# A change to a kernel

A Trainium2 kernel in Tile for eight cores. Each change is traced through the code before it is run; then its result is given, and at the end why.

## The inputs

From the reference program:

~~~python
D_MODEL = 1024
BATCH = 1
SEQ = 1024
DEPTH = 1
HEAD_DIM = 64
BRANCH_WIDTH = D_MODEL // 2
A_GROUPS = ((128, 1), (512, 4), (2048, 16))
A_HEADS = BRANCH_WIDTH // HEAD_DIM
B_HEADS = BRANCH_WIDTH // HEAD_DIM
B_KV_HEADS = B_HEADS // 4
M_HEADS = 4
M_HEAD_DIM = BRANCH_WIDTH // M_HEADS
N_MEM = 256
GRID_W = 64
ROPE_THETA = 10000.0
Q_BLOCK = 128
NORM_EPS = 1e-6
NEG_INF = -1e30
N_BRANCHES = 3
A_QKV = 3 * len(A_GROUPS) * A_HEADS * HEAD_DIM
B_Q = B_HEADS * HEAD_DIM
B_KV = B_KV_HEADS * HEAD_DIM
M_Q = M_HEADS * M_HEAD_DIM
SPLIT_SIZES = (A_QKV, B_Q, B_KV, B_KV, M_Q, BRANCH_WIDTH, BRANCH_WIDTH, BRANCH_WIDTH, N_BRANCHES * D_MODEL)
IN_WIDTH = A_QKV + B_Q + 2 * B_KV + M_Q + 3 * BRANCH_WIDTH + N_BRANCHES * D_MODEL
kernel_name = 'hybrid_dilated_axial_memory_block'
_drawn_inputs = setup_float32
def setup_float32(seed: int = 0) -> dict:
    key = jax.random.key(0)
    ks = jax.random.split(key, 16)
    nrm = jax.random.normal
    f32 = jnp.float32
    return {
        'x': nrm(ks[0], (BATCH, SEQ, D_MODEL), f32),
        'mem': nrm(ks[1], (BATCH, N_MEM, D_MODEL), f32),
        'g_pre': 1.0 + 0.05 * nrm(ks[2], (DEPTH, D_MODEL), f32),
        'w_in': nrm(ks[3], (DEPTH, D_MODEL, IN_WIDTH), f32) * D_MODEL ** -0.5,
        'b_merge': 0.1 * nrm(ks[4], (DEPTH, N_BRANCHES * D_MODEL), f32),
        'q_norm': 1.0 + 0.05 * nrm(ks[5], (DEPTH, HEAD_DIM), f32),
        'k_norm': 1.0 + 0.05 * nrm(ks[6], (DEPTH, HEAD_DIM), f32),
        'g_mem': 1.0 + 0.05 * nrm(ks[7], (DEPTH, D_MODEL), f32),
        'w_mem_kv': nrm(ks[8], (DEPTH, D_MODEL, 2 * M_Q), f32) * D_MODEL ** -0.5,
        'w_br_a': nrm(ks[9], (DEPTH, BRANCH_WIDTH, D_MODEL), f32) * BRANCH_WIDTH ** -0.5,
        'w_br_b': nrm(ks[10], (DEPTH, BRANCH_WIDTH, D_MODEL), f32) * BRANCH_WIDTH ** -0.5,
        'w_br_m': nrm(ks[11], (DEPTH, BRANCH_WIDTH, D_MODEL), f32) * BRANCH_WIDTH ** -0.5,
        'w_out': nrm(ks[12], (DEPTH, D_MODEL, D_MODEL), f32) * D_MODEL ** -0.5,
        'g_post': 1.0 + 0.05 * nrm(ks[13], (DEPTH, D_MODEL), f32),
    }
def setup_float32(seed=0):
    import zlib
    import numpy as np
    out = dict(_drawn_inputs(seed))
    spreads = {}
    factors = {'q_norm': 10.486, 'k_norm': 3.782, 'g_mem': 8.0, 'w_br_a': 5.11}
    for name, (base, spread) in spreads.items():
        noise = np.random.default_rng([zlib.crc32(name.encode()), seed]).standard_normal(out[name].shape)
        drawn = base * np.exp(spread * noise) if base else spread * noise
        out[name] = __import__('jax').numpy.asarray(drawn.astype(out[name].dtype))
    for name, factor in factors.items():
        out[name] = (out[name] * factor).astype(out[name].dtype)
    return out
def setup_inputs():
    return {k: jnp.asarray(v).astype(jnp.bfloat16) for k, v in setup_float32(0).items()}
~~~

## The kernel

This version passes the check below.

~~~python
import numpy as np
import ml_dtypes
import concourse.bass as bass
from concourse import mybir
from concourse.libnrt import PhysicalAddress
from concourse.replica_groups import get_dma_mask_from_physical, logical_to_physical_core_id
BF = mybir.dt.bfloat16
F32 = mybir.dt.float32
ACTF = mybir.ActivationFunctionType
ALU = mybir.AluOpType
AX = mybir.AxisListType
NEG = -1e30
EPS = 1e-6
RG = [list(range(8))]
def input_shard_spec():
    return {}
def _tables():
    s = np.arange(1024).astype(np.float64)
    invA = 10000.0 ** (-np.arange(32) * 2.0 / 64)
    angA = s[None, :] * invA[:, None]
    cA = np.concatenate([np.cos(angA)] * 4, 0)
    sA = np.concatenate([-np.sin(angA), np.sin(angA)] * 2, 0)
    invB = 10000.0 ** (-np.arange(16) * 2.0 / 32)
    row, col = np.floor(s / 64), s % 64
    angB = np.concatenate([row[None] * invB[:, None], col[None] * invB[:, None]], 0)
    cB = np.concatenate([np.cos(angB)] * 4, 0)
    sB = np.concatenate([-np.sin(angB), np.sin(angB)] * 2, 0)
    ident = np.eye(128)
    rot = np.zeros((128, 128))
    for m in range(128):
        b, d = divmod(m, 64)
        rot[b * 64 + (d + 32) % 64, m] = 1.0
    ones64 = np.zeros((128, 128))
    ones64[:64, :64] = 1 / 64
    ones64[64:, 64:] = 1 / 64
    gp = np.zeros((128, 128))
    for m in range(128):
        blk, d = divmod(m, 64)
        b, a, c = d // 32, (d % 32) // 16, d % 16
        gp[blk * 64 + a * 32 + b * 16 + c, m] = 1.0
    gpr = gp @ rot
    p = np.arange(128)
    m0 = [np.where(np.abs(p[:, None] - (np.arange(256)[None] + o)) <= 64, 0.0, NEG) for o in (0, -64, -64, -128)]
    m1 = [np.where(np.abs(128 * h + p[:, None] - (64 * h + np.arange(192)[None])) <= 64, 0.0, NEG) for h in range(2)]
    e1 = [(p[:, None] == 32 * u + p[None] // 4).astype(float) for u in range(4)]
    e2 = [(p[:, None] == 64 * ((p[None] % 16) // 8) + 8 * t + p[None] // 16).astype(float) for t in range(8)]
    q1 = np.where(np.repeat(np.arange(4), 2)[None] == (p[:, None] % 4), 0.0, NEG)
    q1 = np.concatenate([q1] * 4, 1)
    q2 = np.where(np.arange(8)[None] == (p[:, None] % 8), 0.0, NEG)
    q2 = np.concatenate([q2] * 8, 1)
    f = lambda a: np.ascontiguousarray(np.concatenate(a, 1).astype(ml_dtypes.bfloat16))
    return f([ident, rot, ones64, gp, gpr]), f([cB, sB]), f([cA, sA]), f(m0 + m1 + e1 + e2 + [q1, q2])
def kernel(tc, ins, outs):
    nc = tc.nc
    tabs = [nc.inline_tensor(a, name=f"ctab{i}") for i, a in enumerate(_tables())]
    w_in = ins["w_in"][0]
    from contextlib import ExitStack
    with ExitStack() as ctx:
        cp = ctx.enter_context(tc.sbuf_pool(name="const", bufs=1))
        wk = ctx.enter_context(tc.sbuf_pool(name="work", bufs=2))
        ps = ctx.enter_context(tc.psum_pool(name="ps", bufs=2))
        pso = ctx.enter_context(tc.psum_pool(name="pso", bufs=1))
        pid = nc.partition_id()
        hm = pid // 2
        half = pid % 2
        kvh = pid // 4
        nc.scalar.preload_act_table_set("natural_log_exp_and_others")
        onesb = cp.tile([128, 128], BF, name="onesb")
        nc.vector.memset(onesb[:], 1.0)
        warm = cp.tile([128, 512], BF, name="warm", tag="r7")
        nc.vector.memset(warm[:].bitcast(F32), 0.0)
        pw = ps.tile([128, 512], F32, name="pw", tag="mm")
        for i in range(9):
            nc.tensor.matmul(pw[:], onesb[:], warm[:], start=True, stop=True)
        vec = cp.tile([40, 128], BF, name="vec")
        nc.scalar.dma_start(out=vec[0:8, :], in_=ins["g_pre"][0].rearrange("(k p) -> k p", p=128))
        nc.scalar.dma_start(out=vec[8:16, :], in_=ins["g_mem"][0].rearrange("(k p) -> k p", p=128))
        nc.scalar.dma_start(out=vec[16:40, :], in_=ins["b_merge"][0].rearrange("(k p) -> k p", p=128))
        gqk = cp.tile([128, 1], BF, name="gqk")
        nc.gpsimd.dma_start(out=gqk[0:64, :], in_=ins["q_norm"][0].rearrange("(p o) -> p o", o=1))
        nc.gpsimd.dma_start(out=gqk[64:128, :], in_=ins["k_norm"][0].rearrange("(p o) -> p o", o=1))
        kp = lambda ap: ap.rearrange("(k p) c -> p k c", p=128)
        wqkB = cp.tile([128, 8, 128], BF, name="wqkB", tag="r0")
        xall = cp.tile([128, 8, 1024], BF, name="xall", tag="xy")
        xt = [xall[:, T, :] for T in range(8)]
        cs = cp.tile([128, 640], BF, name="cs")
        for T in range(8):
            nc.sync.dma_start(out=xt[T], in_=ins["x"][0, T * 128:(T + 1) * 128, :])
            if T == 0:
                nc.sync.dma_start(out=cs[:], in_=tabs[0][:, :])
            if T == 3:
                nc.sync.dma_start(out=wqkB[:, :, 0:64], in_=kp(w_in[:, bass.ds(pid * 64 + 4608, 64)]))
                nc.sync.dma_start(out=wqkB[:, :, 64:128], in_=kp(w_in[:, bass.ds(kvh * 64 + 5120, 64)]))
        ident, rotm, ones64, gp, gpr = [cs[:, i * 128:(i + 1) * 128] for i in range(5)]
        cbB = cp.tile([128, 2048], BF, name="cbB", tag="r10")
        nc.sync.dma_start(out=cbB[:], in_=tabs[1][:, :])
        cB, sB = cbB[:, 0:1024], cbB[:, 1024:2048]
        wqA = cp.tile([128, 8, 3, 64], BF, name="wqA", tag="r1")
        wkA = cp.tile([128, 8, 3, 64], BF, name="wkA", tag="r2")
        for t, off in ((wqA, 0), (wkA, 1536)):
            for g in range(3):
                nc.sync.dma_start(out=t[:, :, g, :], in_=kp(w_in[:, bass.ds(pid * 64 + off + g * 512, 64)]))
        cbA = cp.tile([128, 2048], BF, name="cbA", tag="r9")
        nc.sync.dma_start(out=cbA[:], in_=tabs[2][:, :])
        cA, sA = cbA[:, 0:1024], cbA[:, 1024:2048]
        wv = cp.tile([128, 8, 4, 64], BF, name="wv", tag="r3")
        for i, off in enumerate((3072, None, 3584, 4096)):
            src = w_in[:, bass.ds(pid * 64 + off, 64)] if off is not None else w_in[:, bass.ds(kvh * 64 + 5248, 64)]
            nc.sync.dma_start(out=wv[:, :, i, :], in_=kp(src))
        cbM = cp.tile([128, 1024 + 384 + 1536 + 96], BF, name="cbM")
        nc.sync.dma_start(out=cbM[:], in_=tabs[3][:, :])
        mk0 = [cbM[:, i * 256:(i + 1) * 256] for i in range(4)]
        mk1 = [cbM[:, 1024 + i * 192:1024 + (i + 1) * 192] for i in range(2)]
        e1 = [cbM[:, 1408 + i * 128:1408 + (i + 1) * 128] for i in range(4)]
        e2 = [cbM[:, 1920 + i * 128:1920 + (i + 1) * 128] for i in range(8)]
        q12 = cbM[:, 2944:3040]
        mem2 = cp.tile([128, 2, 1024], BF, name="mem2", tag="r4")
        nc.sync.dma_start(out=mem2[:], in_=ins["mem"][0].rearrange("(i p) d -> p i d", p=128))
        wkm = cp.tile([128, 8, 2, 128], BF, name="wkm")
        w_mkv = ins["w_mem_kv"][0]
        for j in range(2):
            nc.sync.dma_start(out=wkm[:, :, j, :], in_=kp(w_mkv[:, bass.ds(hm * 128 + 512 * j, 128)]))
        wmq = cp.tile([128, 8, 128], BF, name="wmq")
        nc.sync.dma_start(out=wmq[:], in_=kp(w_in[:, bass.ds(hm * 128 + 5376, 128)]))
        NCH = 5
        wtiles = []
        xy2 = []
        def chunk_dma(i, t):
            if i < 9:
                nc.sync.dma_start(out=t, in_=kp(w_in[:, 5888 + 512 * i:5888 + 512 * (i + 1)]))
            elif i < 11:
                c = slice(512 * (i - 9), 512 * (i - 8))
                nc.sync.dma_start(out=t[0:64], in_=ins["w_br_a"][0].rearrange("(r p) c -> p r c", p=64)[:, :, c])
                nc.sync.dma_start(out=t[64:128], in_=ins["w_br_b"][0].rearrange("(r p) c -> p r c", p=64)[:, :, c])
            elif i == 11:
                nc.sync.dma_start(out=t.rearrange("p k c -> p (k c)").rearrange("p (k c) -> p k c", k=4), in_=kp(ins["w_br_m"][0]))
            else:
                c = slice(512 * (i - 12), 512 * (i - 11))
                nc.sync.dma_start(out=t, in_=kp(ins["w_out"][0][:, c]))
        def prefetch(n=1):
            for _ in range(n):
                i = len(wtiles)
                if i >= 14:
                    return
                if NCH <= i < NCH + 4:
                    j = i - NCH
                    if j % 2 == 0:
                        xy2.append(cp.tile([128, 2, 8, 512], BF, name="wxy", tag=("xy", "ht")[j // 2]))
                    t = xy2[j // 2][:, j % 2]
                else:
                    t = wk.tile([128, 8, 512], BF, name="wch", bufs=NCH)[:]
                chunk_dma(i, t)
                wtiles.append(t)
        epst = cp.tile([128, 1], F32, name="epst")
        nc.vector.memset(epst[:], EPS)
        onet = cp.tile([128, 1], F32, name="onet")
        nc.vector.memset(onet[:], 1.0)
        def rstd_of(ssq, n, tag, w=1):
            ln = wk.tile([128, w], F32, name="ln" + tag)
            nc.scalar.activation(ln[:], ssq, ACTF.Ln, bias=epst[:], scale=1.0 / n)
            r = wk.tile([128, w], F32, name="rs" + tag)
            nc.scalar.activation(r[:], ln[:], ACTF.Exp, scale=-0.5)
            return r
        def norm_rows(t, dve, tag):
            ssq = wk.tile([128, 1], F32, name="ssq" + tag, bufs=4)
            junk = wk.tile([128, 1024], BF, name="junk" + ("d" if dve else "a"), bufs=1)
            if dve:
                nc.vector.tensor_tensor_reduce(out=junk[:], in0=t, in1=t, scale=1.0, scalar=0.0,
                                               op0=ALU.mult, op1=ALU.add, accum_out=ssq[:])
            else:
                nc.scalar.activation(junk[:], t, ACTF.Square, accum_out=ssq[:])
            r = rstd_of(ssq[:], 1024, tag)
            nc.vector.tensor_scalar(out=t, in0=t, scalar1=r[:], scalar2=None, op0=ALU.mult)
            return t
        pvec = ps.tile([128, 40], BF, name="pvec", tag="st")
        nc.tensor.transpose(pvec[:], vec[:], ident[0:40, 0:40])
        vec32 = cp.tile([128, 40], F32, name="vec32")
        nc.vector.tensor_copy(vec32[:], pvec[:])
        gpre32, gmem32, bm32 = vec32[:, 0:8], vec32[:, 8:16], vec32[:, 16:40]
        wqkB2 = cp.tile([128, 8, 128], BF, name="wqkB2", tag="r7")
        for h in range(2):
            for b in range(2):
                nc.gpsimd.tensor_copy(
                    wqkB2[:, :, h * 64 + b * 32:h * 64 + b * 32 + 32].rearrange("p k (a c) -> p k a c", a=2),
                    wqkB[:, :, h * 64:(h + 1) * 64].rearrange("p k (a b c) -> p k b a c", a=2, b=2)[:, :, b])
        hT = cp.tile([128, 8, 1024], BF, name="hT", tag="ht")
        for hf in range(2):
            for k in range(8):
                pt = ps.tile([128, 512], BF, name="pt", tag=("mm", "s", "st")[k % 3])
                for i in range(4):
                    nc.tensor.transpose(pt[:, i * 128:(i + 1) * 128], xt[4 * hf + i][:, k * 128:(k + 1) * 128], ident)
                dst = hT[:, k, hf * 512:(hf + 1) * 512]
                if k % 2 == 0:
                    nc.vector.tensor_scalar(out=dst, in0=pt[:], scalar1=gpre32[:, k:k + 1], scalar2=None, op0=ALU.mult)
                else:
                    nc.scalar.activation(dst, pt[:], ACTF.Copy, scale=gpre32[:, k:k + 1])
        ssqx = cp.tile([128, 8], F32, name="ssqx")
        for T in range(8):
            junk = wk.tile([128, 1024], BF, name="junk" + "ad"[T % 2], bufs=1)
            if T % 2:
                nc.vector.tensor_tensor_reduce(out=junk[:], in0=xt[T], in1=xt[T], scale=1.0, scalar=0.0,
                                               op0=ALU.mult, op1=ALU.add, accum_out=ssqx[:, T:T + 1])
            else:
                nc.scalar.activation(junk[:], xt[T], ACTF.Square, accum_out=ssqx[:, T:T + 1])
        rsx = rstd_of(ssqx[:], 1024, "x", 8)
        xo = cp.tile([128, 1, 1024], BF, name="xo")
        nc.gpsimd.tensor_copy(xo[:], xall[:, bass.ds(pid, 1), :])
        rb = cp.tile([128, 1024], BF, name="rb")
        dgx = wk.tile([128, 8, 128], BF, name="dgx", tag="ropeqr")
        for T in range(8):
            nc.scalar.activation(dgx[:, T, :], ident, ACTF.Copy, scale=rsx[:, T:T + 1])
        for n in range(2):
            p = ps.tile([128, 512], F32, name="prb", tag="s")
            nc.tensor.matmul(p[:], onesb[:], dgx[:, 4 * n:4 * n + 4, :].rearrange("p t c -> p (t c)"), start=True, stop=True)
            nc.scalar.copy(rb[:, n * 512:(n + 1) * 512], p[:])
        hO = cp.tile([128, 8, 128], BF, name="hO")
        prefetch(NCH + 2)
        gpost = cp.tile([128, 1024], BF, name="gpost")
        nc.sync.dma_start(out=gpost[:], in_=ins["g_post"][0:1, :].broadcast_to([128, 1024]))
        def proj(wf, n0):
            p = ps.tile([128, 512], F32, name="pj", tag="mm")
            for k in range(8):
                nc.tensor.matmul(p[:], wf(k), hT[:, k, n0:n0 + 512], start=k == 0, stop=k == 7)
            return p
        gps = ps.tile([128, 2], F32, name="gps", tag="mm")
        nc.tensor.matmul(gps[:, 0:1], gp, gqk[:], start=True, stop=True, skip_group_check=True)
        nc.tensor.matmul(gps[:, 1:2], gpr, gqk[:], start=False, stop=True, skip_group_check=True)
        gq2 = cp.tile([128, 2], F32, name="gq2")
        nc.vector.tensor_copy(gq2[:], gps[:])
        nc.vector.tensor_scalar(out=cB, in0=cB, scalar1=gq2[:, 0:1], scalar2=None, op0=ALU.mult)
        nc.vector.tensor_scalar(out=sB, in0=sB, scalar1=gq2[:, 1:2], scalar2=None, op0=ALU.mult)
        ONE2 = float(np.array([0x3F803F80], np.uint32).view(np.float32)[0])
        QB = cp.tile([128, 1024], BF, name="QB")
        KB = cp.tile([128, 1024], BF, name="KB")
        QA = cp.tile([128, 3, 1024], BF, name="QA")
        KA = cp.tile([128, 3, 1024], BF, name="KA")
        for t in (KB, QB):
            nc.gpsimd.memset(t[64:128, :].bitcast(F32), 0.0)
        nc.gpsimd.memset(KB[64:65, :].bitcast(F32), ONE2)
        for t in (KA, QA):
            for g in range(3):
                nc.gpsimd.memset(t[64:128, g, :].bitcast(F32), 0.0)
        for g in range(3):
            nc.gpsimd.memset(KA[64:65, g, :].bitcast(F32), ONE2)
        QB2 = cp.tile([128, 1024], BF, name="QB2", tag="r5")
        KB2 = cp.tile([128, 1024], BF, name="KB2", tag="r8")
        def rope(wf, C, S, normed, dsts):
            q = wk.tile([128, 1024], BF, name="ropeq")
            qr = wk.tile([128, 1024], BF, name="ropeqr")
            if normed:
                sq = wk.tile([128, 1024], BF, name="sq", tag="junkd", bufs=1)
                lnt = wk.tile([128, 1024], F32, name="lnt", tag="f32t", bufs=1)
            for n in range(2):
                sl = slice(n * 512, (n + 1) * 512)
                p = proj(wf, n * 512)
                if normed:
                    nc.vector.tensor_mul(q[:, sl], p[:], rb[:, sl])
                    nc.scalar.activation(sq[:, sl], q[:, sl], ACTF.Square)
                else:
                    nc.scalar.copy(q[:, sl], p[:])
                pr = ps.tile([128, 512], F32, name="pr", tag="st")
                nc.tensor.matmul(pr[:], rotm, q[:, sl], start=True, stop=True)
                nc.scalar.copy(qr[:, sl], pr[:])
                if normed:
                    pm = ps.tile([128, 512], F32, name="pm", tag="st")
                    nc.tensor.matmul(pm[:], ones64, sq[:, sl], start=True, stop=True)
                    nc.scalar.activation(lnt[:, sl], pm[:], ACTF.Ln, bias=epst[:], scale=1.0)
            t1 = q
            nc.vector.tensor_mul(t1[:], q[:], C)
            nc.vector.tensor_mul(qr[:], qr[:], S)
            if normed:
                nc.vector.tensor_add(t1[:], t1[:], qr[:])
                rst = wk.tile([128, 1024], BF, name="rst", bufs=1)
                nc.scalar.activation(rst[:], lnt[:], ACTF.Exp, scale=-0.5)
                for d, h, e in dsts:
                    nc.vector.tensor_mul(d, t1[64 * h:64 * h + 64], rst[64 * h:64 * h + 64])
                for d, h, e in dsts:
                    nc.vector.tensor_copy(e, d)
            else:
                nc.vector.tensor_add(dsts[0], t1[0:64], qr[0:64])
                nc.gpsimd.tensor_add(dsts[1], t1[64:128], qr[64:128])
        rope(lambda k: wqkB2[:, k, :], cB, sB, True,
             ((QB[0:64, :], 0, QB2[64:128, :]), (KB[0:64, :], 1, KB2[64:128, :])))
        def m_row(m, dsts):
            for n in range(2):
                r = ps.tile([128, 512], F32, name="mrow", tag="s")
                for i in range(4):
                    T = 4 * n + i
                    nc.tensor.matmul(r[64:65, i * 128:(i + 1) * 128], m[:, T:T + 1], ident,
                                     start=i == 0, stop=True, skip_group_check=True)
                for g, dst in enumerate(dsts):
                    sl = slice(n * 512, (n + 1) * 512)
                    if g == 0:
                        nc.vector.tensor_copy(dst[:, sl], r[64:65, :])
                    else:
                        nc.scalar.copy(dst[:, sl], r[64:65, :])
        nc.vector.tensor_mul(cA, cA, rb[:])
        nc.vector.tensor_mul(sA, sA, rb[:])
        wqk2 = cp.tile([128, 8, 2, 64], BF, name="wqk2", tag="r6")
        nc.gpsimd.tensor_copy(wqk2[:, :, 0, :], wqA[:, :, 2, :])
        nc.gpsimd.tensor_copy(wqk2[:, :, 1, :], wkA[:, :, 2, :])
        rope(lambda k: wqA[:, k, 0:2, :], cA, sA, False, (QA[0:64, 0, :], QA[0:64, 1, :]))
        rope(lambda k: wkA[:, k, 0:2, :], cA, sA, False, (KA[0:64, 0, :], KA[0:64, 1, :]))
        rope(lambda k: wqk2[:, k, :, :], cA, sA, False, (QA[0:64, 2, :], KA[0:64, 2, :]))
        VA = cp.tile([128, 2, 8, 128], BF, name="VA")
        nc.gpsimd.memset(VA[:, :, :, 64:128], 1.0)
        VT = cp.tile([128, 1024], BF, name="VT", tag="r10")
        for n in range(2):
            sl = slice(n * 512, (n + 1) * 512)
            p = proj(lambda k: wv[:, k, 2:4, :], n * 512)
            nc.vector.tensor_mul(VT[:, sl], p[:], rb[:, sl])
        for g in (1, 2):
            pv = ps.tile([128, 8, 64], F32, name="pv0", tag="mm")
            for t in range(8):
                if g == 1:
                    o = (t // 2) + 512 * (t % 2)
                    nc.tensor.matmul(pv[:, t, :], VT[0:64, o:o + 509:4], ident[0:64, 0:64],
                                     start=t == 0, stop=True, skip_group_check=True)
                else:
                    for b in range(2):
                        nc.tensor.matmul(pv[64 * b:64 * b + 64, t, :], VT[64:128, t + 8 * b::16], ident[64:128, 64:128],
                                         start=t == 0, stop=True, skip_group_check=True)
            nc.scalar.copy(VA[:, g - 1, :, 0:64], pv[:])
        nc.gpsimd.tensor_mul(hO[:], hT[:, :, bass.ds(pid * 128, 128)],
                             rb[:, bass.ds(pid * 128, 128)].rearrange("p (o c) -> p o c", o=1).broadcast_to([128, 8, 128]))
        mB2 = cp.tile([128, 8, 2], F32, name="mB2")
        mB = cp.tile([128, 8], BF, name="mB")
        for T in range(0, 8, 2):
            for n in range(2):
                sl = slice(n * 512, (n + 1) * 512)
                if n:
                    so = pso.tile([128, 2, 512], F32, name="sBo", tag="o")
                    s0, s1 = so[:, 0, :], so[:, 1, :]
                else:
                    s0 = ps.tile([128, 512], F32, name="sB_", tag="s")[:]
                    s1 = ps.tile([128, 512], F32, name="sB_", tag="s")[:]
                nc.tensor.matmul(s0, QB[0:64, T * 128:(T + 1) * 128], KB[0:64, sl], start=True, stop=True)
                nc.tensor.matmul(s1, QB2[64:128, (T + 1) * 128:(T + 2) * 128], KB2[64:128, sl], start=True, stop=True)
                nc.vector.tensor_reduce(mB2[:, T, n:n + 1], s0, AX.X, ALU.max)
                nc.vector.tensor_reduce(mB2[:, T + 1, n:n + 1], s1, AX.X, ALU.max)
        nc.vector.tensor_reduce(mB[:], mB2[:], AX.X, ALU.max, negate=True)
        m_row(mB, [QB[64:65, :]])
        mkp = cp.tile([128, 1408], BF, name="mkp")
        nc.vector.tensor_scalar(out=mkp[:], in0=cbM[:, 0:1408], scalar1=-float(ml_dtypes.bfloat16(NEG)), scalar2=None, op0=ALU.add)
        w0 = [min(max(128 * t - 64, 0), 768) for t in range(8)]
        mi0 = [0] + [1] * 6 + [3]
        tl0 = lambda X, n, t: X[0:n, 0, t * 128:(t + 1) * 128]
        wn0 = lambda X, n, t: X[0:n, 0, w0[t]:w0[t] + 256]
        tl1 = lambda X, n, t: X[0:n, 1, (t // 2) + 512 * (t % 2):(t // 2) + 512 * (t % 2) + 509:4]
        wn1 = lambda X, n, t: X[0:n, 1, (t // 2) + 256 * (t % 2):(t // 2) + 256 * (t % 2) + 765:4]
        tl2 = lambda X, n, t, b: X[0:n, 2, t + 8 * b::16]
        m0 = cp.tile([128, 8], F32, name="m0")
        m1 = cp.tile([128, 8], F32, name="m1")
        jk = wk.tile([128, 256], BF, name="jk", bufs=1)
        for g, tl, wn, mk, w, mo in ((0, tl0, wn0, lambda t: mk0[mi0[t]], 256, m0), (1, tl1, wn1, lambda t: mk1[t % 2], 192, m1)):
            for tp in range(4):
                s = ps.tile([128, 2, 256], F32, name="sA0", tag="s")
                for i in range(2):
                    t = 2 * tp + i
                    nc.tensor.matmul(s[:, i, 0:w], tl(QA, 128, t), wn(KA, 128, t), start=i == 0, stop=True, skip_group_check=True)
                for i in range(2):
                    t = 2 * tp + i
                    nc.vector.tensor_tensor_reduce(out=jk[:, 0:w], in0=s[:, i, 0:w], in1=mk(t), scale=1.0,
                                                   scalar=-3e38, op0=ALU.add, op1=ALU.max, accum_out=mo[:, t:t + 1])
        s = ps.tile([128, 8, 64], F32, name="sA2", tag="s")
        for t in range(8):
            for b in range(2):
                nc.tensor.matmul(s[64 * b:64 * b + 64, t, :], tl2(QA, 128, t, b), tl2(KA, 128, t, b),
                                 start=t == 0, stop=True, skip_group_check=True)
        mb12 = cp.tile([128, 16], BF, name="mb12")
        nc.vector.tensor_copy(mb12[:, 0:8], m1[:])
        nc.vector.tensor_reduce(mb12[:, 8:16], s[:], AX.X, ALU.max)
        pq = ps.tile([128, 96], F32, name="pq", tag="s")
        for u in range(4):
            nc.tensor.matmul(pq[:, u * 8:(u + 1) * 8], e1[u], mb12[:, 0:8], start=u == 0, stop=True, skip_group_check=True)
        for t in range(8):
            nc.tensor.matmul(pq[:, 32 + t * 8:32 + (t + 1) * 8], e2[t], mb12[:, 8:16], start=False, stop=True, skip_group_check=True)
        pqm = cp.tile([128, 96], F32, name="pqm")
        nc.vector.tensor_add(pqm[:], pq[:], q12)
        mn = cp.tile([128, 2, 8], F32, name="mn")
        nc.vector.tensor_reduce(mn[:, 0, :].rearrange("p (h u) -> p h u", h=2),
                                pqm[:, 0:32].rearrange("p (u r h) -> p h u r", u=4, r=4), AX.X, ALU.max)
        nc.vector.tensor_reduce(mn[:, 1, :], pqm[:, 32:96].rearrange("p (t j) -> p t j", t=8), AX.X, ALU.max)
        mj = cp.tile([128, 8], F32, name="mj")
        nc.vector.tensor_max(mj[:], mn[:, 0, :], mn[:, 1, :])
        nc.vector.tensor_max(mj[:], mj[:], m0[:])
        mA = cp.tile([128, 8], BF, name="mA")
        nc.vector.tensor_scalar(out=mA[:], in0=mj[:], scalar1=-1.0, scalar2=None, op0=ALU.mult)
        m_row(mA, [QA[64:65, g, :] for g in range(3)])
        V0 = cp.tile([128, 8, 256], BF, name="V0")
        nc.gpsimd.memset(V0[:, :, 64:192], 1.0)
        for t in range(0, 8, 2):
            pv = ps.tile([128, 2, 128], F32, name="pv1", tag="mm")
            for i in range(2):
                for k in range(8):
                    nc.tensor.matmul(pv[:, i, :], hT[:, k, (t + i) * 128:(t + i + 1) * 128], wv[:, k, 0:2, :],
                                     start=k == 0 and i == 0, stop=k == 7, skip_group_check=True)
            for i in range(2):
                nc.scalar.activation(V0[:, t + i, :].rearrange("p (b c) -> p b c", c=64)[:, 0:4:3, :],
                                     pv[:, i, :].rearrange("p (b c) -> p b c", c=64), ACTF.Copy, scale=rsx[:, t + i:t + i + 1])
        pa2 = cp.tile([128, 8, 2, 64], BF, name="pa2", tag="r5")
        nc.gpsimd.memset(pa2[:], 0.0)
        oAB = cp.tile([128, 1024], BF, name="oAB")
        recvAB = cp.tile([128, 8, 128], BF, name="recvAB")
        recvM = cp.tile([128, 8, 128], BF, name="recvM")
        def normalize(o, num, den, dst, w):
            rc = wk.tile([128, w], F32, name="nrc", tag="f32t", bufs=1)
            for n in range(2):
                sl = slice(n * w // 2, (n + 1) * w // 2)
                nc.scalar.activation(rc[num, sl], o[den, sl], ACTF.Ln)
                nc.scalar.activation(rc[num, sl], rc[num, sl], ACTF.Exp, scale=-1.0)
                nc.vector.tensor_mul(dst[:, sl], o[num, sl], rc[num, sl])
        def a2a(dst, src, stream):
            with tc.collective(replica_groups=RG, shared_outs=[dst], sems=1, stream=stream) as cc:
                (r,) = cc.sems
                inc = cc.remote_dma_broadcast_einops(dst, src, remote_sem=r, rearrange="R p S c -> S p R c")
                cc.wait_inc(r, inc, acquire=[dst], expected_ns=7000)
        oB = pso.tile([128, 1024], F32, name="oB", tag="o")
        for kt in range(8):
            for n in range(2):
                sl = slice(n * 512, (n + 1) * 512)
                st = ps.tile([128, 512], F32, name="st", tag="st")
                nc.tensor.matmul(st[:], KB[:, kt * 128:(kt + 1) * 128], QB[:, sl], start=True, stop=True)
                pb = wk.tile([128, 512], BF, name="pb", tag="pa", bufs=5)
                nc.scalar.activation(pb[:], st[:], ACTF.Exp, scale=0.125)
                nc.tensor.matmul(oB[:, sl], V0[:, kt, 128:256], pb[:], start=kt == 0, stop=kt == 7)
        normalize(oB, slice(64, 128), slice(0, 64), oAB[64:128, :], 1024)
        a2a(recvAB[64:128], oAB[64:128, :].rearrange("p (S c) -> p S c", S=8), "b")
        oA = pso.tile([128, 1024], F32, name="oA", tag="o")
        started = set()
        def pvmm(bank, out, lhsT, rhs):
            nc.tensor.matmul(out, lhsT, rhs, start=bank not in started, stop=True, skip_group_check=True)
            started.add(bank)
        for g, tl, wn, w in ((0, tl0, wn0, 256), (1, tl1, wn1, 192)):
            for tp in range(4):
                st = ps.tile([128, 2, 256], F32, name="stA", tag="st")
                pa = wk.tile([128, 2, 256], BF, name="pa", bufs=5)
                for i in range(2):
                    nc.tensor.matmul(st[:, i, 0:w], tl(KA, 128, 2 * tp + i), wn(QA, 128, 2 * tp + i),
                                     start=i == 0, stop=True, skip_group_check=True)
                nc.scalar.activation(pa[:, :, 0:w], st[:, :, 0:w], ACTF.Exp, scale=0.125)
                mo = 1024 if g else 256 * ((tp + 1) // 2)
                nc.vector.tensor_tensor(out=pa[:, :, 0:w], in0=pa[:, :, 0:w],
                                        in1=mkp[:, mo:mo + 2 * w].rearrange("p (i c) -> p i c", i=2), op=ALU.min)
                for i in range(2):
                    t = 2 * tp + i
                    for b in range(2):
                        if g == 0:
                            lo = w0[t]
                            x0, x1 = max(lo, 512 * b), min(lo + 256, 512 * b + 512)
                            o = oA[:, x0:x1]
                        else:
                            lo = 64 * i
                            x0, x1 = max(lo, 128 * b), min(lo + 192, 128 * b + 128)
                            o = oA[:, 4 * x0 + tp:4 * (x1 - 1) + tp + 1:4]
                        if x1 > x0:
                            pvmm(b, o, V0[:, t, 0:128] if g == 0 else VA[:, 0, t, :], pa[:, i, x0 - lo:x1 - lo])
        st = ps.tile([128, 8, 64], F32, name="stA2", tag="st")
        for t in range(8):
            for b in range(2):
                nc.tensor.matmul(st[64 * b:64 * b + 64, t, :], tl2(KA, 128, t, b), tl2(QA, 128, t, b),
                                 start=t == 0, stop=True, skip_group_check=True)
        for b in range(2):
            r = slice(64 * b, 64 * b + 64)
            nc.scalar.activation(pa2[r, :, b, :], st[r], ACTF.Exp, scale=0.125)
        oA2 = oA[:].rearrange("p (h l b j) -> p h j b l", h=2, b=2, j=8)
        for t in range(8):
            for h in range(2):
                pvmm(h, oA2[:, h, t], VA[:, 1, t, :], pa2[:, t, :, 32 * h:32 * h + 32])
        normalize(oA, slice(0, 64), slice(64, 128), oAB[0:64, :], 1024)
        a2a(recvAB[0:64], oAB[0:64, :].rearrange("p (S c) -> p S c", S=8), "a")
        memT = cp.tile([128, 8, 256], BF, name="memT")
        ms = [norm_rows(mem2[:, i, :], False, "m") for i in range(2)]
        for k in range(8):
            if k % 2 == 0:
                pt = ps.tile([128, 2, 256], BF, name="ptm", tag="mm")
            for i in range(2):
                nc.tensor.transpose(pt[:, k % 2, i * 128:(i + 1) * 128], ms[i][:, k * 128:(k + 1) * 128], ident)
            if k % 2:
                nc.scalar.copy(memT[:, k - 1:k + 1, :], pt[:])
        for k in range(8):
            nc.vector.tensor_scalar(out=wkm[:, k], in0=wkm[:, k], scalar1=gmem32[:, k:k + 1], scalar2=None, op0=ALU.mult)
        kmT = cp.tile([128, 256], BF, name="kmT")
        p = ps.tile([128, 256], F32, name="pkm", tag="mm")
        for k in range(8):
            nc.tensor.matmul(p[:], wkm[:, k, 0, :], memT[:, k, :], start=k == 0, stop=k == 7)
        nc.scalar.copy(kmT[:], p[:])
        vm = cp.tile([128, 2, 128], BF, name="vm")
        p = ps.tile([128, 2, 128], F32, name="pvm", tag="mm")
        for i in range(2):
            for k in range(8):
                nc.tensor.matmul(p[:, i, :], memT[:, k, i * 128:(i + 1) * 128], wkm[:, k, 1, :], start=k == 0, stop=k == 7)
        nc.scalar.copy(vm[:], p[:])
        mqT = cp.tile([128, 512], BF, name="mqT")
        p = ps.tile([128, 512], F32, name="pmq", tag="mm")
        for k in range(8):
            nc.tensor.matmul(p[:], wmq[:, k, :], hT[:, k, bass.ds(half * 512, 512)], start=k == 0, stop=k == 7)
        nc.scalar.copy(mqT[:], p[:])
        nc.gpsimd.tensor_mul(mqT[:], mqT[:], rb[:, bass.ds(half * 512, 512)])
        mM = cp.tile([128, 4], F32, name="mM")
        for j in range(2):
            s = ps.tile([128, 2, 256], F32, name="sM", tag="st")
            for i in range(2):
                nc.tensor.matmul(s[:, i, :], mqT[:, (2 * j + i) * 128:(2 * j + i + 1) * 128], kmT[:], start=i == 0, stop=True, skip_group_check=True)
            nc.vector.tensor_reduce(mM[:, 2 * j:2 * j + 2], s[:], AX.X, ALU.max, negate=True)
        dg = cp.tile([128, 4, 128], BF, name="dg")
        for i in range(4):
            nc.vector.tensor_scalar(out=dg[:, i, :], in0=ident, scalar1=mM[:, i:i + 1], scalar2=None, op0=ALU.mult)
        om = pso.tile([128, 2, 512], F32, name="om", tag="o")
        sc_m = 128 ** -0.5
        for kt in range(2):
            st = ps.tile([128, 512], F32, name="stM", tag="st")
            nc.tensor.matmul(st[:], kmT[:, kt * 128:(kt + 1) * 128], mqT[:], start=True, stop=False)
            nc.tensor.matmul(st[:], onesb[:], dg[:].rearrange("p i c -> p (i c)"), start=False, stop=True)
            pb = wk.tile([128, 512], BF, name="pb", tag="pa", bufs=5)
            nc.scalar.activation(pb[:], st[:], ACTF.Exp, scale=sc_m)
            nc.tensor.matmul(om[:, 0, :], vm[:, kt, :], pb[:], start=kt == 0, stop=kt == 1)
            nc.tensor.matmul(om[:, 1, :], onesb[:], pb[:], start=kt == 0, stop=kt == 1)
        rcm = wk.tile([128, 512], F32, name="rcM", tag="f32t", bufs=1)
        nc.scalar.activation(rcm[:], om[:, 1, :], ACTF.Ln)
        nc.scalar.activation(rcm[:], rcm[:], ACTF.Exp, scale=-1.0)
        oM = cp.tile([128, 2, 512], BF, name="oM")
        nc.vector.tensor_mul(oM[:, 0, :], om[:, 0, :], rcm[:])
        nc.vector.tensor_copy(oM[:, 1, :], oM[:, 0, :])
        a2a(recvM[:], oM[:].rearrange("p h (q c) -> p (h q) c", q=4), "m")
        prefetch(2)
        def sigmoid_exp(out, e):
            nc.scalar.activation(e, e, ACTF.Ln, bias=onet[:])
            nc.scalar.activation(out, e, ACTF.Exp, scale=-1.0)
        wg = wtiles
        gt = cp.tile([128, 12, 128], BF, name="gt", tag="r1")
        def silu(p, dst):
            nc.vector.tensor_copy(dst, p[:])
            e = wk.tile([128, 4, 128], F32, name="eg")
            nc.scalar.activation(e[:], p[:], ACTF.Exp, scale=-1.0)
            nc.vector.tensor_scalar(out=e[:], in0=e[:], scalar1=1e18, scalar2=None, op0=ALU.min)
            th = wk.tile([128, 4, 128], BF, name="th", tag="th", bufs=3)
            sigmoid_exp(th[:], e[:])
            nc.vector.tensor_mul(dst, dst, th[:])
        px = ps.tile([128, 4, 128], F32, name="pg", tag="mm")
        py = ps.tile([128, 4, 128], F32, name="pg", tag="s")
        for q in range(2):
            for i in range(4):
                for k in range(8):
                    for hh, (p, c) in enumerate(((px, i), (py, i)) if q == 0 else ((py, 4 + i), (px, 4 + i))):
                        nc.tensor.matmul(p[64 * hh:64 * hh + 64, i, :], wg[hh][:, k, c * 64:(c + 1) * 64], hO[:, k, :],
                                         start=k == 0 and i == 0, stop=k == 7, skip_group_check=True)
        silu(px, gt[:, 0:4, :])
        silu(py, gt[:, 4:8, :])
        prefetch(2)
        p = ps.tile([128, 4, 128], F32, name="pg", tag="mm")
        for i in range(4):
            for k in range(8):
                nc.tensor.matmul(p[:, i, :], wg[2][:, k, i * 128:(i + 1) * 128], hO[:, k, :],
                                 start=k == 0 and i == 0, stop=k == 7, skip_group_check=True)
        silu(p, gt[:, 8:12, :])
        prefetch()
        mgs = [cp.tile([128, 12, 128], BF, name="mg0", tag="r2"), cp.tile([128, 12, 128], BF, name="mg1")]
        mgv = lambda q: mgs[q // 3][:, (q % 3) * 4:(q % 3) * 4 + 4, :]
        for q in range(6):
            p = ps.tile([128, 4, 128], F32, name="pmg", tag=("s", "mm")[q % 2])
            for i in range(4):
                for k in range(8):
                    nc.tensor.matmul(p[:, i, :], wg[3 + q][:, k, i * 128:(i + 1) * 128], hO[:, k, :],
                                     start=k == 0 and i == 0, stop=k == 7, skip_group_check=True)
            e = wk.tile([128, 4, 128], F32, name="eg")
            for i in range(4):
                c = 4 * q + i
                nc.vector.tensor_scalar(out=e[:, i, :], in0=p[:, i, :], scalar1=bm32[:, c:c + 1], scalar2=-40.0,
                                        op0=ALU.add, op1=ALU.max)
            nc.scalar.activation(e[:], e[:], ACTF.Exp, scale=-1.0)
            sigmoid_exp(mgv(q), e[:])
            prefetch()
        gAB = cp.tile([128, 8, 128], BF, name="gAB", tag="r0")
        for j in range(2):
            nc.vector.tensor_mul(gAB[64:128, 4 * j:4 * j + 4], recvAB[64:128, 4 * j:4 * j + 4], gt[64:128, 4 - 4 * j:8 - 4 * j, :])
        nc.vector.tensor_mul(gAB[0:64], recvAB[0:64], gt[0:64, 0:8, :])
        gM = cp.tile([128, 4, 128], BF, name="gM")
        selM = recvM[:].rearrange("p (m h) c -> p m h c", h=2)
        nc.vector.tensor_mul(gM[:].rearrange("p m (h c) -> p m h c", h=1), selM[:, :, bass.ds(kvh, 1), :],
                             gt[:, 8:12, :].rearrange("p m (h c) -> p m h c", h=1))
        mT = cp.tile([128, 8, 128], BF, name="mT", tag="r7")
        wbM = wtiles[11].rearrange("p k c -> p (k c)").rearrange("p (k c) -> p k c", k=4)
        tm = []
        for q in range(2):
            p = ps.tile([128, 4, 128], F32, name="pym", tag="s")
            for i in range(4):
                c = slice((4 * q + i) * 128, (4 * q + i + 1) * 128)
                for k in range(4):
                    nc.tensor.matmul(p[:, i, :], wbM[:, k, c], gM[:, k, :], start=k == 0 and i == 0, stop=k == 3, skip_group_check=True)
            t = wk.tile([128, 4, 128], BF, name="tym")
            nc.vector.tensor_mul(t[:], p[:], mgv(4 + q))
            tm.append(t)
        for q in range(4):
            wbAB = wtiles[9 + q // 2]
            pa_ = ps.tile([128, 2, 128], F32, name="pya", tag="mm")
            pb_ = ps.tile([128, 2, 128], F32, name="pyb", tag="st")
            for i in range(2):
                c = (2 * (q % 2) + i) * 128
                for k in range(8):
                    for hh, p in enumerate((pa_, pb_)):
                        r = slice(64 * hh, 64 * hh + 64)
                        nc.tensor.matmul(p[:, i, :], wbAB[r, k, c:c + 128], gAB[r, k, :],
                                         start=k == 0 and i == 0, stop=k == 7, skip_group_check=True)
            o = slice(2 * (q % 2), 2 * (q % 2) + 2)
            tb = wk.tile([128, 2, 128], BF, name="tyb", tag="th", bufs=3)
            nc.vector.tensor_mul(tb[:], pb_[:], mgv(2 + q // 2)[:, o])
            ta = wk.tile([128, 2, 128], BF, name="tya", tag="th", bufs=3)
            nc.vector.tensor_mul(ta[:], pa_[:], mgv(q // 2)[:, o])
            nc.vector.tensor_add(tb[:], tb[:], tm[q // 2][:, o])
            nc.vector.tensor_add(mT[:, 2 * q:2 * q + 2, :], ta[:], tb[:])
        po = [ps.tile([128, 512], F32, name="po", tag="s") for _ in range(2)]
        ssq = wk.tile([128, 2], F32, name="ssqo")
        junk = wk.tile([128, 1024], BF, name="junka", bufs=1)
        yf = wk.tile([128, 1024], F32, name="yf", tag="f32t", bufs=1)
        for kk in range(2):
            for n in range(2):
                for k in range(4 * kk, 4 * kk + 4):
                    nc.tensor.matmul(po[n][:], mT[:, k, :], wtiles[12 + n][:, k, :], start=k == 0, stop=k == 7)
        b0 = wk.tile([128, 1], F32, name="b0")
        for n in range(2):
            sl = slice(n * 512, (n + 1) * 512)
            nc.scalar.activation(junk[:, sl], po[n][:], ACTF.Square, accum_out=ssq[:, n:n + 1])
            if n == 0:
                nc.vector.tensor_scalar(out=b0[:], in0=ssq[:, 0:1], scalar1=1.0 / 1024, scalar2=EPS, op0=ALU.mult, op1=ALU.add)
            nc.vector.tensor_mul(yf[:, sl], po[n][:], gpost[:, sl])
        lno = wk.tile([128, 1], F32, name="lno")
        nc.scalar.activation(lno[:], ssq[:, 1:2], ACTF.Ln, bias=b0[:], scale=1.0 / 1024)
        r = wk.tile([128, 1], F32, name="rso")
        nc.scalar.activation(r[:], lno[:], ACTF.Exp, scale=-0.5)
        y = cp.tile([128, 1024], BF, name="y", tag="r6")
        NP = 4
        W = 1024 // NP
        for n in range(NP):
            sl = slice(n * W, (n + 1) * W)
            nc.vector.scalar_tensor_tensor(out=y[:, sl], in0=yf[:, sl], scalar=r[:], in1=xo[:, 0, sl], op0=ALU.mult, op1=ALU.add)
        yall = [wk.tile([128, 4, 1024], BF, name="wch", bufs=NCH) for _ in range(2)]
        with tc.collective(replica_groups=RG, shared_outs=[t[:] for t in yall], sems=NP, stream="y") as cc:
            for arm in tc.SwitchCoreId([mybir.EngineType.Pool, mybir.EngineType.SP], n=512):
                rank = arm.logical % 8
                if rank == 0:
                    cc.wait_entry_barrier(synchronizes=[t[:] for t in yall])
                    total = 0
                    for q in range(1, 8):
                        src = logical_to_physical_core_id(arm.logical + q, arm.node_id_4)
                        total += get_dma_mask_from_physical(src, arm.pa.phys).bit_count()
                    nc.sync.dma_start(out=outs[0][0, 0:128, :], in_=y[:])
                    for n in range(NP):
                        sl = slice(n * W, (n + 1) * W)
                        cc.wait_inc(cc.sems[n], total, acquire=[t[:, :, sl] for t in yall])
                        for j in range(2):
                            lo = 1 - j
                            nc.sync.dma_start(
                                out=outs[0][0, 512 * j + 128 * lo:512 * j + 512, sl].rearrange("(r p) c -> p r c", p=128),
                                in_=yall[j][:, lo:4, sl])
                else:
                    tgt = PhysicalAddress.from_phys(
                        logical_to_physical_core_id(arm.logical - rank, arm.node_id_4), node_id=arm.node_id_4)
                    for n in range(NP):
                        sl = slice(n * W, (n + 1) * W)
                        cc.remote_dma(yall[rank // 4][:, rank % 4, sl], y[:, sl], remote_sem=cc.sems[n], pid=tgt.pnc, routing_id=tgt.rid,
                                      dma_engine_mask=get_dma_mask_from_physical(arm.pa.phys, tgt.phys))
~~~

## The check

Each version is built for the chip and then run in the instruction-level simulator with its race detector on. The run must end, and the outputs must be finite and agree with the reference within bounds. A version can fail by a data race, a semaphore race, a deadlock, NaN or inf, wrong values, a read of memory that it has not written, or a refusal by the build. The simulator fills memory that was never written with NaN and refuses most reads of bytes that still belong to an earlier tile. Tile gives a tile its slot at its first write; tiles of one tag take their slots in the order in which the code first writes them, while other ready work may be reordered; a deadlock over slots is found when the kernel is built.

## Change 1, to the kernel above

~~~diff
--- before.py
+++ after.py
@@ -407,8 +407,7 @@
             rc = wk.tile([128, w], F32, name="nrc", tag="f32t", bufs=1)
             for n in range(2):
                 sl = slice(n * w // 2, (n + 1) * w // 2)
-                nc.scalar.activation(rc[num, sl], o[den, sl], ACTF.Ln)
-                nc.scalar.activation(rc[num, sl], rc[num, sl], ACTF.Exp, scale=-1.0)
+                nc.vector.reciprocal(rc[num, sl], o[den, sl])
                 nc.vector.tensor_mul(dst[:, sl], o[num, sl], rc[num, sl])
         def a2a(dst, src, stream):
             with tc.collective(replica_groups=RG, shared_outs=[dst], sems=1, stream=stream) as cc:
@@ -625,9 +624,9 @@
                 nc.vector.tensor_scalar(out=b0[:], in0=ssq[:, 0:1], scalar1=1.0 / 1024, scalar2=EPS, op0=ALU.mult, op1=ALU.add)
             nc.vector.tensor_mul(yf[:, sl], po[n][:], gpost[:, sl])
         lno = wk.tile([128, 1], F32, name="lno")
-        nc.scalar.activation(lno[:], ssq[:, 1:2], ACTF.Ln, bias=b0[:], scale=1.0 / 1024)
+        nc.vector.tensor_scalar(out=lno[:], in0=ssq[:, 1:2], scalar1=1.0 / 1024, scalar2=b0[:], op0=ALU.mult, op1=ALU.add)
         r = wk.tile([128, 1], F32, name="rso")
-        nc.scalar.activation(r[:], lno[:], ACTF.Exp, scale=-0.5)
+        nc.gpsimd.tensor_scalar(out=r[:], in0=lno[:], scalar1=-0.5, scalar2=None, op0=ALU.pow)
         y = cp.tile([128, 1024], BF, name="y", tag="r6")
         NP = 4
         W = 1024 // NP
~~~

### Trace

1. The hunks, without judgement.
 - Hunk 1 is in `normalize`. The ScalarE `Ln` and in-place `Exp(scale=-1.0)` become `nc.vector.reciprocal(rc[num, sl], o[den, sl])`. It touches `oB` or `oA` in PSUM (tag "o", two banks) and `nrc` (tag "f32t", one slot, fp32).
 - Hunk 2 is the final norm. `lno` now comes from a VectorE `tensor_scalar` (multiply by 1/1024, add `b0[:]`). `r` now comes from a GpSimd `tensor_scalar` with `ALU.pow` and -0.5. All of these are [128,1] fp32 in SBUF. No tag, semaphore or shape changes.

2. Hunk 1, indices. The first call is `normalize(oB, slice(64, 128), slice(0, 64), oAB[64:128, :], 1024)`. Trip n=0 has `sl` 0:512, one 2 KiB bank; trip n=1 has 512:1024, the other bank. Input partitions are 0-63, output 64-127. Is a partition shift legal on VectorE? The kernel already makes one there: `nc.vector.tensor_copy(e, d)` takes `QB[0:64, :]` into `QB2[64:128, :]`, and both spans are 64 wide and start on a quadrant. The second call shifts 64-127 to 0-63. The single tensor input is PSUM fp32 and the output is SBUF fp32, which the Trainium skill's PSUM page permits to VectorE.

3. Hunk 1, written bytes. Which half holds the denominators? For `oB`, lhsT is `V0[:, kt, 128:256]`. Columns 128:192 are ones by `nc.gpsimd.memset(V0[:, :, 64:192], 1.0)`, so partitions 0-63 hold the sums and 64-127 the values: `den` is right. For `oA`, `V0[:, t, 0:128]` has values first and ones second, and `VA[:, :, :, 64:128]` is ones; `den` 64-127 is right. The following `tensor_mul` reads `rc[num, sl]`, exactly the region the reciprocal wrote in that trip. The rows of `rc` outside `num` are never read.

4. Hunk 1, values. exp(-ln d) equals 1/d. Could d be zero or infinite? Each query's shift is the negated maximum of its scores, placed in row 64 against ones in the K tiles, so the largest term stays near 1 apart from bf16 rounding of that maximum. In group A, `ALU.min` against 0 or about 1e30 removes out-of-window terms before the sum. A zero d would also have made `Ln` produce an infinity in the version that passes, on the same data. The direct reciprocal avoids two table errors, so accuracy moves the safe way.

5. Hunk 1, order. Reciprocal and multiply are consecutive VectorE instructions with a read after write on `rc`. The Trainium skill's Vector page says the pipeline drain alone does not make that safe; here Tile tracks the tile dependency and emits the wait. For n=0 the reads of bank 0 follow its last matmul through the same tracking, and the bank rules are kept because Tile serializes engines per bank. In tag "f32t" the sequence `lnt`, `nrc` (B), `nrc` (A), `rcM`, `yf` is unchanged, and each `nrc` release needs only its own reciprocals and multiplies. Does the move close a cycle over `oB` and `oA` in the one "o" slot? `oA`'s first matmul waits for `oB`'s multiplies, which wait only for the new reciprocal and the finished matmuls. No cycle forms.

6. Hunk 2, `lno`. `b0` is ssq0/1024 + EPS, so `lno` is (ssq0+ssq1)/1024 + EPS, the argument formerly given to `Ln`. An immediate together with a pointer scalar already occurs in mirror order: `scalar1=bm32[:, c:c + 1], scalar2=-40.0`. `ssq[:, 1:2]` is written by ScalarE `accum_out` at n=1 and `b0` by VectorE at n=0. Both writes precede the read in the trace, so both become waits. Both SBUF operands start at partition 0, so the quadrant hang condition is not met.

7. Hunk 2, `r`. GpSimd reads `lno` and writes `r`, both SBUF, so its lack of PSUM access is not touched. Is `pow` implemented on that engine? The Trainium skill does not say; nothing printed shows another `pow`, so this remains open. Numerically the base is at least about EPS and positive, so x^-0.5 is finite and equals exp(-0.5 ln x). Cores stay on their own 16 partitions.

8. Hunk 2, consumer. `scalar_tensor_tensor(... scalar=r[:] ...)` on VectorE now waits on GpSimd instead of ScalarE. `r` is fp32 [128,1]; `yf` and `xo` start at partition 0. The collective's sends depend on `y` as before, and no `wait_inc` count changes. Removing ScalarE instructions leaves no hand-written wait behind, since none existed.

9. Forecast. The riskiest new access is the shifted PSUM read by `reciprocal`; it closes on matching 64-row spans and the ones columns from `V0[:, :, 64:192]`. The only residue is acceptance of `pow` on GpSimd, which would show as a build refusal. The version is expected to pass.

Verdict before the run: it passes the check (chance of passing: 86 in 100).

### Result

The version was refused by the build.

~~~text
AssertionError: tensor_scalar on nc.gpsimd: op0=pow and op1=bypass must each be one of bypass, add, subtract, mult, max, min, is_equal, is_gt, is_ge, is_le, is_lt, the Pool engine's TENSOR_SCALAR op set (neuron-cc: NCC_IXCG966 "Instruction engine check failed (Pool)"; a bit-vector op pair is a Vector-engine-only form there, NCC_IBIR766). not_equal and the bit-vector ops run on nc.vector.tensor_scalar; divide, pow, mod and abs_max on neither engine's tensor_scalar
~~~

## Trying a fix

Step 7 of the trace left this open and step 9 named it as the only residue: `pow` on GpSimd. The message refuses `op0=pow` with `op1=bypass` on `nc.gpsimd`, the new line that writes `r`. It adds that `pow` runs on neither engine's `tensor_scalar`, so a move to VectorE would not help; ScalarE's `Exp` of `Ln` must return.

~~~diff
--- before.py
+++ after.py
@@ -627,5 +627,6 @@
         nc.vector.tensor_scalar(out=lno[:], in0=ssq[:, 1:2], scalar1=1.0 / 1024, scalar2=b0[:], op0=ALU.mult, op1=ALU.add)
         r = wk.tile([128, 1], F32, name="rso")
-        nc.gpsimd.tensor_scalar(out=r[:], in0=lno[:], scalar1=-0.5, scalar2=None, op0=ALU.pow)
+        nc.scalar.activation(lno[:], lno[:], ACTF.Ln)
+        nc.scalar.activation(r[:], lno[:], ACTF.Exp, scale=-0.5)
         y = cp.tile([128, 1024], BF, name="y", tag="r6")
         NP = 4
~~~

The refused instruction is gone. `lno` keeps its VectorE sum, then ScalarE takes `Ln` in place and `Exp` with scale -0.5, both in the preloaded table set and both forms used in `normalize` before the change. The value equals the passing version's. No tile or tag is added. What remains untested is the `reciprocal` that shifts partitions from PSUM to SBUF, and `tensor_scalar` with an immediate followed by a pointer scalar; either could be refused, though similar forms stand in the kernel. Chance of passing: 88 in 100.

The patched version passed the check.

The run confirms that the build accepts the return to `Ln` and `Exp`, and that the reciprocal and the new `lno` sum pass with it; it was not run on a chip. The patch cures the fault and gives up only the `pow` on GpSimd. The final norm therefore again has its `Ln` and `Exp` activations on ScalarE, as before the change, now with the new VectorE sum in front of them; hunk 1 is kept whole. "must return" is too strong: `nc.vector.reciprocal` and a `Sqrt` activation are another route. The in-place `Ln` form stands in `sigmoid_exp`, not in `normalize`. "equals" holds up to rounding.

## Why change 1 failed

The rule that decides the case is the checker's, given in its message: an engine accepts an ALU operation only in an instruction form whose set includes it, and this is tested while the kernel is built. Shapes, buffers and values play no part. Before the change, the -0.5 power was taken by a ScalarE `Exp` of an `Ln`, so no `tensor_scalar` carried it.

On a chip. The build refuses this version, so no program exists and nothing reaches a chip.

The trace in hindsight. Step 7 went wrong. It asked "Is `pow` implemented on that engine?", wrote that this "remains open", and moved on to the numerics. Step 9 then treated the open point as a residue and forecast a pass, though it did name the build refusal as the form a failure would take. The printed code showed that this line was the kernel's only `ALU.pow` and its only `nc.gpsimd.tensor_scalar`; the other GpSimd compute calls are `tensor_copy`, `memset`, `tensor_add` and `tensor_mul`. No printed line supported that pairing, so legality deserved the most doubt. The exact rule needed knowledge of the checker.

Step 9 also ranked the shifted PSUM read by `reciprocal` as riskiest; the patched version keeps that read and passes. Step 4 holds on the shift: group B's row maximum is over all keys, and group A's is joint over its three groups, as is the sum that `oA` collects.

To carry over. When a change moves an ALU operation to `nc.gpsimd.tensor_scalar`, check that operation against the Pool engine's `tensor_scalar` set, which excludes pow. The same check is due on `nc.vector.tensor_scalar`, where the message rules out `pow` as well. An operation that appears nowhere else in a passing kernel should weigh against a pass until its engine and instruction form are known to accept it.
